# Transformer block with token mixers, gated feed-forward layer and embedding gate

A Trainium2 kernel in Tile, and a series of changes to it. Each change is traced through the code, then its result is given.

The kernel keeps the residual transposed in four `h4` tiles and runs a list `steps`, most of which multiply one four-row weight slab with activation tiles on TensorE. `load_slab` runs up to two steps ahead: it brings the slab into `raw`, and ScalarE and VectorE split it into a rounded part `whi` and a remainder `wlo`, as `split` does for activations. Products accumulate in the `mm` PSUM banks, and the `evac` functions combine them with normalisation factors, gates and residuals on VectorE and ScalarE. Convolution, pooling and the mixers' own normalisation chains are deferred into `bg` and `fill` and traced by `pump`, between steps or from `flush`. All buffers are pool tiles with a fixed slot count per tag, and the tracked reads and writes of each tile order the engines.

## The inputs

The reference program's inputs, by name, type and shape:

~~~text
x: float32 [1, 256, 2048]
p: float32 [1, 1, 256, 256]
norm_mix_g: float32 [1, 2048]
w_in: float32 [1, 2048, 4096]
sgu_ln_g: float32 [1, 4, 128]
sgu_ln_b: float32 [1, 4, 128]
sgu_w: float32 [1, 4, 128, 128]
sgu_b: float32 [1, 4, 128]
sc_conv_w: float32 [1, 3, 512]
cf_conv_w: float32 [1, 31, 512]
cf_conv_b: float32 [1, 512]
cf_ln_g: float32 [1, 512]
cf_ln_b: float32 [1, 512]
pool_w: float32 [1, 4, 128, 128]
pool_scale: float32 [1, 512]
w_out: float32 [1, 2048, 2048]
norm_ffn_g: float32 [1, 2048]
w_gate: float32 [1, 2048, 5632]
w_up: float32 [1, 2048, 5632]
w_down: float32 [1, 5632, 2048]
norm_ple_g: float32 [1, 2048]
w_ple_gate: float32 [1, 2048, 2048]
w_ple_proj: float32 [1, 256, 2048]
final_norm_g: float32 [2048]
~~~

## The kernel

This version passes the check below.

~~~python
from collections import deque
from contextlib import ExitStack
import concourse.bass as bass
import concourse.tile as tile
from concourse import mybir
from concourse.masks import make_identity
from concourse._compat import with_exitstack
F32 = mybir.dt.float32
F32R = mybir.dt.float32r
I32 = mybir.dt.int32
AF = mybir.ActivationFunctionType
ALU = mybir.AluOpType
P = 128
T = 256
TT = T // P
D = 2048
KD = D // P
GW = 512
HEADS = 4
CONF = 31
PLE = 256
EPS = 1e-6
POOLS = (2, 4, 8, 16)
PADC = CONF - 1
PADP = 16
FFN_CUTS = (3, 3, 3, 2)
AHEAD = 2
X_SQUARES = 4
CONV_DVE = 5
BUDGET = 2.4
BUDGET_OUT = 2.6
OVERDRAFT = 2.0
WARM = 8
_SECTIONS = (
    ("g_mix", 16), ("g_ffn", 16), ("g_ple", 16), ("g_fin", 16),
    ("cf_b", 4), ("cf_g", 4), ("cf_lb", 4), ("pool_s", 4), ("sgu_g", 4),
    ("sc_w", 12), ("cf_w", 4 * CONF),
)
_AT, _n = {}, 0
for _name, _w in _SECTIONS:
    _AT[_name] = _n
    _n += _w
NPAR = _n
@with_exitstack
def trunk(ctx: ExitStack, tc: tile.TileContext, xT, pT, par, w_in, sgu_wT, sgu_lb, sgu_b,
          pool_w, w_out, w_gate, w_up, w_down, w_pg, w_pp, g_last, outT, out_last):
    nc = tc.nc
    PS = bass.MemoryType.PSUM
    const = ctx.enter_context(tc.tile_pool(name="const", bufs=1))
    hp_ = ctx.enter_context(tc.tile_pool(name="resid", bufs=1))
    asp = ctx.enter_context(tc.tile_pool(name="asp", bufs=28))
    rawp = ctx.enter_context(tc.tile_pool(name="rawp", bufs=3))
    wsp = ctx.enter_context(tc.tile_pool(name="wsp", bufs=6))
    work = ctx.enter_context(tc.tile_pool(name="work", bufs=1))
    mm = ctx.enter_context(tc.tile_pool(name="mm", bufs=6, space=PS))
    aux = ctx.enter_context(tc.tile_pool(name="aux", bufs=2, space=PS))
    def act(out, in_, func=AF.Copy, bias=0.0, scale=1.0):
        nc.scalar.activation(out, in_, func, bias=bias, scale=scale)
    def tt(out, a, b, op):
        nc.vector.tensor_tensor(out=out, in0=a, in1=b, op=op)
    def ts(out, a, s1, op0, s2=None, op1=ALU.bypass):
        nc.vector.tensor_scalar(out=out, in0=a, scalar1=s1, scalar2=s2, op0=op0, op1=op1)
    def stt(out, a, s, b, op0, op1):
        nc.vector.scalar_tensor_tensor(out=out, in0=a, scalar=s, in1=b, op0=op0, op1=op1)
    def short():
        return work.tile([P, T], F32, tag="short", name="short", bufs=9)
    def duo(pad=PADP):
        return work.tile([P, 2, PADP + T], F32, tag="duo", name="duo", bufs=5)[:, :, PADP - pad:]
    def long_duo(pad=0):
        t = work.tile([P, 2, PADC + T], F32, tag="long_duo", name="long_duo", bufs=6)
        return t[:, :, PADC - pad:]
    def both(row):
        return row.rearrange("p (a t) -> p a t", a=1).broadcast_to([P, 2, T])
    def wide():
        return work.tile([P, 512], F32, tag="wide", name="wide", bufs=4)
    def bank():
        return mm.tile([P, 512], F32, tag="mm", name="ps_mm")
    def wk(tag, n=T, bufs=2):
        return work.tile([P, n], F32, tag=tag, name=tag, bufs=bufs)
    def split(src, scale=None):
        a = asp.tile([P, 2, T], F32R, tag="a", name="a")
        hi = a[:, 0, :]
        if scale is None:
            act(hi, src)
            tt(a[:, 1, :], src, hi.bitcast(F32), ALU.subtract)
        else:
            act(hi, src, scale=scale)
            stt(a[:, 1, :], src, scale, hi.bitcast(F32), ALU.mult, ALU.subtract)
        return a
    def rsqrt(v, n, tag):
        y = wk(tag + "y", n)
        a = wk(tag + "a", n)
        q = wk(tag + "q", n)
        ts(y.bitcast(I32), v.bitcast(I32), -0.5, ALU.mult, float(0x5F3759DF), ALU.add)
        ts(a, v, -0.5, ALU.mult)
        for _ in range(3):
            if n > TT:
                tt(q, y, y, ALU.mult)
                tt(q, q, a, ALU.mult)
            else:
                for i in range(n):
                    c = slice(i, i + 1)
                    stt(q[:, c], y[:, c], a[:, c], y[:, c], ALU.mult, ALU.mult)
            stt(y, q, 1.5, y, ALU.add, ALU.mult)
        return y
    prm = const.tile([P, NPAR], F32, name="prm")
    def col(name, j):
        return prm[:, _AT[name] + j:_AT[name] + j + 1]
    ones = const.tile([P, P], F32, name="ones")
    nc.vector.memset(ones, 1.0)
    act(const.tile([P, 1], F32, name="warm"), ones[:, 0:1], AF.Sigmoid)
    ps_warm = aux.tile([P, 512], F32, tag="aux", name="ps_warm")
    for _ in range(WARM):
        nc.tensor.matmul(ps_warm[:, :P], ones, ones, start=True, stop=True)
    ident = const.tile([P, P], F32, name="ident")
    make_identity(nc, ident)
    ones_r = const.tile([P, P], F32R, name="ones_r")
    act(ones_r, ones)
    h4 = [hp_.tile([P, 4, T], F32, name=f"h{i}") for i in range(KD // 4)]
    h = [h4[k // 4][:, k % 4, :] for k in range(KD)]
    pp = [None] * KD
    def bcast_rows(col_tile, n=TT):
        dg = work.tile([P, 2, T], F32R, tag="dg", name="dg", bufs=1)
        for t in range(n):
            hi, lo = dg[:, 0, t * P:(t + 1) * P], dg[:, 1, t * P:(t + 1) * P]
            act(hi, ident, scale=col_tile[:, t:t + 1])
            stt(lo, ident, col_tile[:, t:t + 1], hi.bitcast(F32), ALU.mult, ALU.subtract)
        def rows():
            ps = aux.tile([P, 512], F32, tag="aux", name="ps_bc")[:, :n * P]
            nc.tensor.matmul(ps, ones_r, dg[:, 0, :n * P], start=True, stop=False)
            nc.tensor.matmul(ps, ones_r, dg[:, 1, :n * P], start=False, stop=True)
            return ps
        return rows
    def token_sums(x):
        ps = aux.tile([P, 512], F32, tag="aux", name="ps_sum")
        for t in range(TT):
            nc.tensor.matmul(ps[:, t:t + 1], x[:, t * P:(t + 1) * P], ones[:, 0:1],
                             start=True, stop=True)
        return ps[:, :TT]
    def rms(acc):
        v = wk("rv", TT)
        ts(v, token_sums(acc), 1.0 / D, ALU.mult, EPS, ALU.add)
        r_tok = rsqrt(v, TT, "rs")
        rows = bcast_rows(r_tok)
        def second():
            r = wk("r")
            act(r, rows())
            return r
        return r_tok, second
    def square(j, acc):
        if j == 0:
            act(acc, h[0], AF.Square)
        else:
            sq = short()
            act(sq, h[j], AF.Square)
            tt(acc, acc, sq, ALU.add)
    steps = []
    now, credit = [0], [0]
    bg, fill = [], deque()
    def load_slab(i, w, k0, nk, cols, hold=False):
        n = sum(c for _, c in cols)
        raw = rawp.tile([P, 4, 512], F32, tag="raw", name="raw")
        def load(s, e):
            src = w[(k0 + s) * P:(k0 + e) * P, :]
            if len(cols) == 1:
                c0 = cols[0][0]
                nc.sync.dma_start(
                    out=raw[:, s:e, :n],
                    in_=src.rearrange("(k p) n -> p k n", p=P)[:, :, c0:c0 + n])
            else:
                (c0, cn), b = cols[0], cols[0][0] // GW
                for k in range(s, e):
                    nc.sync.dma_start(
                        out=raw[:, k, :n].rearrange("p (b c) -> p b c", b=2),
                        in_=src[(k - s) * P:(k - s + 1) * P, :].rearrange("p (b c) -> p b c", c=GW)[
                            :, b:b + 2, c0 % GW:c0 % GW + cn])
        def load_x(s, e):
            nc.sync.dma_start(
                out=h4[i][:, s:e, :],
                in_=xT.rearrange("(k p) t -> p k t", p=P)[:, 4 * i + s:4 * i + e, :])
        if hold:
            load(0, nk)
            parts = []
            for s in range(nk):
                hi = asp.tile([P, 2, T], F32R, tag="a", name="hold_hi").rearrange("p a t -> p (a t)")
                lo = asp.tile([P, 2, T], F32R, tag="a", name="hold_lo").rearrange("p a t -> p (a t)")
                act(hi, raw[:, s, :])
                tt(lo, raw[:, s, :], hi.bitcast(F32), ALU.subtract)
                parts.append((hi, lo))
            return parts
        step = 1 if i == 0 else 2 if i < KD // 4 else nk
        for s in range(0, nk, step):
            load(s, s + step)
            if i < KD // 4:
                load_x(s, s + step)
            if i == s == 0:
                nc.sync.dma_start(out=prm, in_=par)
        parts = []
        half = 1 if i == 0 else 2
        for s in range(0, nk, half):
            if i < KD // 4:
                for k in range(4 * i + s, 4 * i + s + half):
                    xs.append(split(h[k], col("g_mix", k)))
            hi = wsp.tile([P, 2, 512], F32R, tag="whi", name="whi")
            lo = wsp.tile([P, 2, 512], F32R, tag="wlo", name="wlo")
            e = min(half, nk - s)
            act(hi[:, :e, :n], raw[:, s:s + e, :n])
            tt(lo[:, :e, :n], raw[:, s:s + e, :n], hi[:, :e, :n].bitcast(F32), ALU.subtract)
            parts += [(hi[:, j, :], lo[:, j, :]) for j in range(e)]
        if X_SQUARES <= i < X_SQUARES + KD // 4:
            x = h4[i - X_SQUARES]
            for q in range(2):
                sq = sums1 if i == X_SQUARES and q == 0 else duo(0)
                act(sq, x[:, 2 * q:2 * q + 2, :], AF.Square)
                if sq is not sums1:
                    tt(sums1, sums1, sq, ALU.add)
            if i == X_SQUARES + 3:
                tt(acc1, sums1[:, 0, :], sums1[:, 1, :], ALU.add)
        return parts
    def defer(cost, fn, wait=0):
        bg.append((now[0] + wait, cost, fn))
    def pump(n):
        credit[0] += n
        while credit[0] > -OVERDRAFT:
            i = next((i for i, x in enumerate(bg) if x[0] <= now[0]), None)
            if i is not None:
                _, cost, fn = bg.pop(i)
            elif fill and credit[0] > 0:
                cost, fn = fill.popleft()
            else:
                credit[0] = min(credit[0], 0.0)
                return
            fn()
            credit[0] -= cost
    def spend(cost):
        credit[0] -= cost
    def flush():
        while bg or fill:
            now[0] += 0 if any(x[0] <= now[0] for x in bg) else 1
            pump(1e9)
        credit[0] = 0
    def group(w, cols, k0s, acts, evac, budget=0.0, hooks=None, wide_out=False, ms=None):
        n = sum(c for _, c in cols) // P
        ps, begun = [], set()
        def body(i, k0, nk, parts):
            last = i == len(k0s) - 1
            if i == 0:
                ps.extend(bank() for _ in range(n if wide_out else n // 2))
            tiles = acts(i)
            def product(m, j, low, first=False, final=False):
                c, a = slice(m * P, (m + 1) * P), tiles[j]
                w = parts[j][low][:, c]
                if wide_out:
                    o, r = ((ps[m][:, T:], a[:, 0, :]) if low
                            else (ps[m], a.rearrange("p a t -> p (a t)")))
                    nc.tensor.matmul(o, w, r, start=first, stop=final)
                    return
                o = ps[m // 2][:, m % 2 * T:(m % 2 + 1) * T]
                nc.tensor.matmul(o, w, a[:, 0, :], start=first, stop=final and low == 1)
                if not low:
                    nc.tensor.matmul(o, w, a[:, 1, :], start=False, stop=final)
            order = list(ms or range(n))
            if not last:
                runs = [[(m, j) for m in order] for j in range(nk)]
            else:
                runs = [[(m, j) for j in range(nk)] for m in order]
            for q, run_ in enumerate(runs):
                parity = q % 2 if i or not last else 0
                for low in ((0, 1), (1, 0))[parity]:
                    for m, j in run_:
                        b = m if wide_out else m // 2
                        st = b not in begun
                        begun.add(b)
                        sp = (last and j == nk - 1 and low == 1 - parity
                              and (wide_out or m % 2 == 1))
                        product(m, j, low, st, sp)
                if last:
                    m = order[q]
                    if wide_out:
                        evac(m, ps[m])
                    elif m % 2:
                        evac(m // 2, ps[m // 2].rearrange("p (a t) -> p a t", a=2))
            for f in (hooks or {}).get(i, ()):
                f()
        for i, (k0, nk) in enumerate(k0s):
            steps.append(((w, k0, nk, cols), lambda p, i=i, k0=k0, nk=nk: body(i, k0, nk, p), budget))
    def paired(evac):
        held = {}
        def f(m, ps):
            p = m // 2
            if p not in held:
                held[p] = duo(0)
            z = held[p][:, m % 2, :]
            act(z, ps[:, T:])
            tt(z, ps[:, :T], z, ALU.add)
            spend(0.45)
            if m % 2:
                evac(p, held[p])
        return f
    def token_products(ps, t, tiles, parts, start, stop, x=slice(0, 512)):
        c = slice(t * P, (t + 1) * P)
        for j, (a, (whi, wlo)) in enumerate(zip(tiles, parts)):
            nc.tensor.matmul(ps, a[:, 0, c], whi[:, x], start=start and j == 0, stop=False)
            nc.tensor.matmul(ps, a[:, 0, c], wlo[:, x], start=False, stop=False)
            nc.tensor.matmul(ps, a[:, 1, c], whi[:, x], start=False,
                             stop=stop and j == len(tiles) - 1)
    def run():
        ready = deque()
        for i, (_, body, budget) in enumerate(steps):
            while len(ready) <= AHEAD and i + len(ready) < len(steps):
                slab = steps[i + len(ready)][0]
                ready.append(load_slab(i + len(ready), *slab) if slab else None)
            now[0] = i
            body(ready.popleft())
            pump(budget)
    xs = []
    acc1, sums1 = wk("acc", bufs=2), duo(0)
    full = [(i, 4) for i in range(0, KD, 4)]
    r1 = r1sq = r_tok1 = None
    small = {}
    def load_small():
        wm = const.tile([P, HEADS, P], F32, name="wmT")
        nc.sync.dma_start(out=wm, in_=sgu_wT.rearrange("h s t -> s h t"))
        lnb = wide().rearrange("p (h d) -> p h d", h=HEADS)
        nc.sync.dma_start(
            out=lnb, in_=sgu_lb.rearrange("(o h) d -> o h d", o=1).broadcast_to([P, HEADS, P]))
        bsb = const.tile([P, HEADS, P], F32, name="bsb")
        nc.sync.dma_start(
            out=bsb, in_=sgu_b.rearrange("(o h) d -> o h d", o=1).broadcast_to([P, HEADS, P]))
        plw = const.tile([P, HEADS, P], F32, name="plw")
        nc.sync.dma_start(out=plw, in_=pool_w.rearrange("g c d -> c g d"))
        nc.gpsimd.affine_select(out=wm, in_=wm, compare_op=ALU.is_ge, fill=0.0, base=0,
                                pattern=[[0, HEADS], [1, P]], channel_multiplier=-1)
        act(wm, wm, scale=0.5)
        rec = const.tile([P, PADP], F32, name="rec")
        nc.gpsimd.iota(rec, pattern=[[1, PADP]], base=1, channel_multiplier=0,
                       allow_small_or_imprecise_dtypes=True)
        nc.vector.reciprocal(out=rec, in_=rec)
        small.update(wm=wm, bsb=bsb, plw=plw, rec=rec)
        def bias():
            ps = aux.tile([P, 512], F32, tag="aux", name="ps_b").rearrange("p (h t) -> p h t", h=HEADS)
            for hd in range(HEADS):
                nc.tensor.matmul(ps[:, hd, :], lnb[:, hd, :], wm[:, hd, :], start=True, stop=True)
            stt(bsb, bsb, 0.5, ps, ALU.mult, ALU.add)
        defer(0.6, bias, 3)
    mix = [None] * KD
    sig_c, hc, cv2 = {}, {}, {}
    def evac_c(q):
        def f(p, ps):
            spend(0.9)
            z = duo(0)
            tt(z, ps, both(r1), ALU.mult)
            if p == 1:
                act(z, z, AF.Sigmoid)
                sig_c[q] = z
                return
            hc[q] = long_duo(PADC)
            nc.gpsimd.memset(hc[q][:, :, :PADC], 0.0)
            tt(hc[q][:, :, PADC:], z, sig_c[q], ALU.mult)
            fill.append((0.0, lambda: conv0(q)))
            for k in range(1, CONF):
                fill.append((0.6 if k % CONV_DVE else 0.8, lambda k=k: conv(q, k)))
        return f
    def conv0(q):
        cv2[q] = work.tile([P, 2, T], F32, tag="cv", name="cv", bufs=2)
        for a in range(2):
            i = 2 * q + a
            act(cv2[q][:, a, :], hc[q][:, a, :T], AF.Identity, bias=col("cf_b", i), scale=col("cf_w", i))
    def conv(q, k):
        by_act = k % CONV_DVE
        prod = duo(0) if by_act else None
        for a in range(2):
            i = 2 * q + a
            x, w = hc[q][:, a, k:k + T], col("cf_w", k * 4 + i)
            if by_act:
                act(prod[:, a, :], x, scale=w)
            else:
                stt(cv2[q][:, a, :], x, w, cv2[q][:, a, :], ALU.mult, ALU.add)
        if by_act:
            tt(cv2[q], cv2[q], prod, ALU.add)
        if k == CONF - 1 and q == 1:
            defer(0.6, c_mean, 1)
    def total(s, a, b):
        tt(s, a, b, ALU.add)
        tt(s[:, 0, :], s[:, 0, :], s[:, 1, :], ALU.add)
        return s[:, 0, :]
    def c_mean():
        mean = wk("cm", TT)
        ts(mean, token_sums(total(duo(0), cv2[0], cv2[1])), 1.0 / GW, ALU.mult)
        rows = bcast_rows(mean)
        defer(1.4, lambda: c_centre(rows), 1)
    def c_centre(rows):
        mean = both(rows())
        sqs = []
        for q in range(2):
            tt(cv2[q], cv2[q], mean, ALU.subtract)
            sqs.append(duo(0))
            act(sqs[q], cv2[q], AF.Square)
        defer(1.5, lambda: c_var(sqs), 1)
    def c_var(sqs):
        v = wk("cvv", TT)
        ts(v, token_sums(total(sqs[0], *sqs)), 1.0 / GW, ALU.mult, EPS, ALU.add)
        rows = bcast_rows(rsqrt(v, TT, "rs"))
        defer(4.0, lambda: c_out(rows), 1)
    def c_out(rows):
        r = both(rows())
        for q in range(2):
            tt(cv2[q], cv2[q], r, ALU.mult)
            y, sg = duo(0), duo(0)
            for a in range(2):
                i = 2 * q + a
                act(y[:, a, :], cv2[q][:, a, :], AF.Identity, bias=col("cf_lb", i),
                    scale=col("cf_g", i))
            act(sg, y, AF.Sigmoid)
            tt(y, y, sg, ALU.mult)
            for a in range(2):
                mix[8 + 2 * q + a] = split(y[:, a, :])
    def gelu2(z, s, g):
        act(s, z, AF.Square)
        act(s, s, AF.Identity, bias=1.0, scale=0.044715)
        tt(s, s, z, ALU.mult)
        act(s, s, AF.Tanh, scale=0.7978845608028654)
        stt(g, s, 1.0, z, ALU.add, ALU.mult)
    xn = {}
    def group_v(budget, hooks):
        ps = []
        def body(k0, parts):
            if k0 == 0:
                ps.extend(bank() for _ in range(TT))
            for t in range(TT):
                token_products(ps[t], t, xs[k0:k0 + 4], parts, k0 == 0, k0 + 4 == KD)
                if t and k0 // 4 in hooks:
                    hooks[k0 // 4]()
                if k0 + 4 == KD:
                    spend(1.3)
                    z = wide()
                    act(z, ps[t], scale=r_tok1[:, t:t + 1])
                    xn[t] = wide()
                    gelu2(z, wide(), xn[t])
                    defer(1.7, lambda t=t: v_stats(t))
        for k0 in range(0, KD, 4):
            steps.append(((w_in, k0, 4, [(GW, GW)]), lambda p, k0=k0: body(k0, p), budget))
    def v_stats(t):
        st = wk("vst", HEADS * 6).rearrange("p (a s) -> p a s", s=6)
        mv = wk("vmv", HEADS * 2).rearrange("p (a s) -> p a s", s=2)
        for hd in range(HEADS):
            nc.vector.bn_stats(out=st[:, hd, :], in_=xn[t][:, hd * P:(hd + 1) * P])
        for hd in range(HEADS):
            nc.vector.bn_aggr(out=mv[:, hd, :], in_=st[:, hd, :])
        v = wk("vvar", HEADS)
        ts(v, mv[:, :, 1], 4 * EPS, ALU.add)
        rs = rsqrt(v, HEADS, "vr")
        nm = wk("vnm", HEADS)
        stt(nm, mv[:, :, 0], -1.0, rs, ALU.mult, ALU.mult)
        for hd in range(HEADS):
            c = slice(hd * P, (hd + 1) * P)
            act(xn[t][:, c], xn[t][:, c], AF.Identity, bias=nm[:, hd:hd + 1],
                scale=rs[:, hd:hd + 1])
    def evac_u(p, ps):
        spend(2.0)
        z, u = duo(0), long_duo()
        tt(z, ps, both(r1), ALU.mult)
        gelu2(z, duo(0), u)
        defer(2.0, lambda: sgu(p, u), 1)
    def sgu(p, u):
        sp = aux.tile([P, 512], F32, tag="aux", name="ps_sp").rearrange(
            "p (m a t) -> p m a t", m=2, a=TT)
        o = duo(0)
        for a in range(2):
            m = 2 * p + a
            for t in range(TT):
                nc.tensor.matmul(sp[:, a, t, :], xn[t][:, m * P:(m + 1) * P], small["wm"][:, m, :],
                                 start=True, stop=True)
        for a in range(2):
            m = 2 * p + a
            b3 = small["bsb"][:, m:m + 1, :].broadcast_to([P, TT, P])
            stt(o[:, a, :].rearrange("p (a t) -> p a t", a=TT), sp[:, a], col("sgu_g", m), b3,
                ALU.mult, ALU.add)
        tt(o, o, u, ALU.mult)
        for a in range(2):
            mix[2 * p + a] = split(o[:, a, :])
    hb, cb = {}, {}
    def evac_bh(p, ps):
        spend(0.6)
        hb[p] = long_duo()
        tt(hb[p], ps, both(r1sq), ALU.mult)
    def evac_bc(p, ps):
        spend(0.6)
        q = duo(2)
        nc.gpsimd.memset(q[:, :, :2], 0.0)
        tt(q[:, :, 2:], ps, hb[p], ALU.mult)
        def finish():
            cb[p] = long_duo()
            for a in range(2):
                c = cb[p][:, a, :]
                act(c, q[:, a, :T], scale=col("sc_w", 2 * p + a))
                for k in (1, 2):
                    stt(c, q[:, a, k:k + T], col("sc_w", 4 * k + 2 * p + a), c, ALU.mult, ALU.add)
            tt(cb[p], cb[p], both(r1), ALU.mult)
        defer(2.2, finish)
    def evac_bb(p, ps):
        spend(1.3)
        if p not in cb:
            flush()
        o = duo(0)
        tt(o, ps, cb[p], ALU.mult)
        for a in range(2):
            mix[4 + 2 * p + a] = split(o[:, a, :])
    def evac_d(p, ps):
        spend(0.6)
        z = duo()
        nc.gpsimd.memset(z[:, :, :PADP], 0.0)
        tt(z[:, :, PADP:], ps, both(r1), ALU.mult)
        defer(2.0 + p, lambda: pool(p, z))
    def pool(p, z):
        out = duo(0)
        for a in range(2):
            w, d, s = POOLS[2 * p + a], 1, z[:, a, :]
            sums = [duo()[:, 0, :], duo()[:, 0, :]] if w > 2 else []
            while d < w:
                last = 2 * d == w
                n = out[:, a, :] if last else sums[0]
                lo = PADP if last else 2 * d
                tt(n if last else n[:, lo:], s[:, lo:], s[:, lo - d:PADP + T - d], ALU.add)
                s, d = n, 2 * d
                sums.reverse()
            s = out[:, a, :]
            stt(s[:, :w], s[:, :w], float(w), small["rec"][:, :w], ALU.mult, ALU.mult)
            stt(s, s, 1.0 / w, z[:, a, PADP:], ALU.mult, ALU.subtract)
        def project():
            po = aux.tile([P, 512], F32, tag="aux", name="ps_po")
            for a in range(2):
                nc.tensor.matmul(po[:, a * T:(a + 1) * T], small["plw"][:, 2 * p + a, :],
                                 out[:, a, :], start=True, stop=True)
            for a in range(2):
                m = 2 * p + a
                mix[12 + m] = split(po[:, a * T:(a + 1) * T], col("pool_s", m))
        defer(0.8, project, 1)
    CA, CG = 5 * GW, 6 * GW
    x4 = lambda i: xs[4 * i:4 * i + 4]
    late = []
    first = {}
    def evac_first(p, ps):
        late.append((p, ps))
    def stats_first():
        nonlocal r_tok1
        r_tok1, first["second"] = rms(acc1)
    def rest_first():
        nonlocal r1, r1sq
        r1 = const.tile([P, T], F32, name="r1")
        act(r1, first["second"]())
        r1sq = const.tile([P, T], F32, name="r1sq")
        act(r1sq, r1, AF.Square)
        for p, ps in late:
            evac_c(0)(p, ps)
        load_small()
    group(w_in, [(CA, 256), (CG, 256)], full, x4, paired(evac_first), ms=(2, 3, 0, 1), wide_out=True)
    group_v(BUDGET, {1: stats_first, 2: rest_first})
    group(w_in, [(CA + 256, 256), (CG + 256, 256)], full, x4, paired(evac_c(1)), BUDGET, ms=(2, 3, 0, 1), wide_out=True)
    group(w_in, [(0, GW)], full, x4, paired(evac_u), BUDGET, wide_out=True)
    group(w_in, [(7 * GW, GW)], full, x4, paired(evac_d), BUDGET, wide_out=True)
    group(w_in, [(2 * GW, GW)], full, x4, paired(evac_bh), BUDGET, wide_out=True)
    group(w_in, [(4 * GW, GW)], full, x4, paired(evac_bc), BUDGET, wide_out=True)
    group(w_in, [(3 * GW, GW)], full, x4, paired(evac_bb), BUDGET, wide_out=True)
    stats = {}
    def stats_hooks(acc, key):
        def one():
            stats[key] = rms(acc)
        def two():
            stats[key] = stats[key][0], stats[key][1]()
        return one, two
    def add_residual(j, ps):
        tt(h[j], ps[:, :T], h[j], ALU.add)
        tt(h[j], ps[:, T:], h[j], ALU.add)
    hs = [None] * KD
    acc2 = wk("acc", bufs=2)
    def out_group(g, order):
        last = order[-1] == 2
        def ev(m, ps):
            spend(0.9 + 0.75 * last)
            j = 4 * g + m
            add_residual(j, ps)
            if last:
                hs[j] = split(h[j], col("g_ffn", j))
                square(j, acc2)
        def tiles(i):
            k = 4 * order[i]
            if any(t is None for t in mix[k:k + 4]):
                flush()
            return mix[k:k + 4]
        group(w_out, [(g * GW, GW)], [(4 * k, 4) for k in order], tiles, ev, BUDGET_OUT,
              wide_out=True)
    for k_order in ((0, 3, 1), (2,)):
        for g in range(4):
            out_group(g, k_order)
    hs2 = [None] * KD
    acc3 = wk("acc", bufs=2)
    def ffn(g0, ng, final):
        acts = []
        gs = {}
        def ev_gate(m, ps):
            l = short()
            act(l, ps[:, T:])
            z = short()
            tt(z, ps[:, :T], l, ALU.add)
            tt(z, z, stats["ffn"][1], ALU.mult)
            s = short()
            act(s, z, AF.Sigmoid)
            tt(s, s, stats["ffn"][1], ALU.mult)
            gs[m] = short()
            tt(gs[m], z, s, ALU.mult)
        def ev_up(m, ps):
            l = short()
            act(l, ps[:, T:])
            o = short()
            tt(o, ps[:, :T], l, ALU.add)
            tt(o, o, gs[m], ALU.mult)
            acts.append(split(o))
        h4s = lambda i: hs[4 * i:4 * i + 4]
        for g in range(g0, g0 + ng):
            group(w_gate, [(g * GW, GW)], full, h4s, ev_gate, wide_out=True,
                  hooks={i + 1: [f] for i, f in enumerate(stats_hooks(acc2, "ffn"))}
                  if g == 0 else None)
            group(w_up, [(g * GW, GW)], full, h4s, ev_up, wide_out=True)
        for g in range(4):
            def ev(m, ps, g=g):
                j = 4 * g + m
                add_residual(j, ps)
                if final:
                    hs2[j] = split(h[j], col("g_ple", j))
                    square(j, acc3)
            group(w_down, [(g * GW, GW)], [(4 * g0 + k, 4) for k in range(0, 4 * ng, 4)],
                  lambda i: acts[4 * i:4 * i + 4], ev, wide_out=True,
                  hooks={0: [(lambda: load_p()) if g == 2 else (lambda: p_tiles(0))]}
                  if final and g > 1 else None)
    g0 = 0
    for ng in FFN_CUTS:
        ffn(g0, ng, g0 + ng == sum(FFN_CUTS))
        g0 += ng
    psp = []
    def p_tiles(i):
        if not psp:
            for k in range(PLE // P):
                psp.append(split(pk[0][:, k, :]))
        return psp
    def evac_p(g):
        def f(p, ps):
            pp2 = long_duo()
            act(pp2, ps)
            pp[4 * g + 2 * p:4 * g + 2 * p + 2] = [pp2[:, a, :] for a in range(2)]
        return f
    pp_last = [None] * TT
    def p_last(parts):
        a = p_tiles(0)
        for t in range(TT):
            ps = bank()
            token_products(ps, t, a, parts, True, True)
            pp_last[t] = wide()
            act(pp_last[t], ps)
    pk = []
    def load_p():
        pk.append(duo(0))
        nc.sync.dma_start(out=pk[0], in_=pT.rearrange("(k p) t -> p k t", p=P))
    ple_stats = stats_hooks(acc3, "ple")
    for g in range(3):
        group(w_pp, [(g * GW, GW)], [(0, 2)], p_tiles, evac_p(g),
              hooks={0: [ple_stats[0]]} if g == 2 else None)
    steps.append(((w_pp, 0, 2, [(3 * GW, GW)]), p_last, 0.0))
    acc4 = wk("acc", bufs=2)
    h_last, base, g_row = [None] * TT, [], []
    def load_g():
        t = asp.tile([P, 2, T], F32R, tag="a", name="g_row").bitcast(F32)
        g_row.append(t.rearrange("p a t -> p (a t)"))
        nc.sync.dma_start(out=g_row[0], in_=g_last.broadcast_to([P, GW]))
    def turn(t):
        ps = aux.tile([P, 512], F32, tag="aux", name="ps_turn")
        for m in range(4):
            nc.tensor.transpose(ps[:, m * P:(m + 1) * P], h[12 + m][:, t * P:(t + 1) * P], ident)
        h_last[t] = wide()
        act(h_last[t], ps)
    def base_sums():
        base.append(wk("base", TT, bufs=1))
        ts(base[0], token_sums(acc4), 1.0 / D, ALU.mult, EPS, ALU.add)
    waiting = []
    def gated():
        if waiting:
            j, z = waiting.pop()
            tt(z, z, pp[j], ALU.mult)
            tt(h[j], h[j], z, ALU.add)
            square(j, acc4)
            act(h[j], h[j], scale=col("g_fin", j))
    for g in range(3):
        def ev(m, ps, g=g):
            z, l = short(), short()
            act(l, ps[:, T:])
            tt(z, ps[:, :T], l, ALU.add)
            tt(z, z, stats["ple"][1], ALU.mult)
            act(z, z, AF.Sigmoid)
            gated()
            waiting.append((4 * g + m, z))
            if m == 3:
                gated()
        def ev2(p, ps, g=g):
            z = duo(0)
            tt(z, ps, both(stats["ple"][1]), ALU.mult)
            act(z, z, AF.Sigmoid)
            for a in range(2):
                waiting.append((4 * g + 2 * p + a, z[:, a, :]))
                gated()
        hooks = {0: [ple_stats[1], load_g], 1: [lambda: turn(0)], 2: [lambda: turn(1)]}
        group(w_pg, [(g * GW, GW)], full, lambda i: hs2[4 * i:4 * i + 4], (ev, ev, ev2)[g],
              wide_out=g < 2, hooks=hooks if g == 0 else None)
    held, out_rest = [], []
    outT3 = outT.rearrange("(k p) t -> p k t", p=P)
    z_last, zg_last, part = [None] * TT, [None] * TT, [None] * TT
    def gate_last(t, q, ps):
        if q == 0:
            z_last[t] = asp.tile([P, 2, T], F32R, tag="a", name="z_last").bitcast(F32)
            zg_last[t] = wide()
            part[t] = wk("part", 2)
        z, x = z_last[t][:, q, :], slice(q * T, (q + 1) * T)
        act(z, ps, AF.Sigmoid, scale=stats["ple"][0][:, t:t + 1])
        tt(z, z, pp_last[t][:, x], ALU.mult)
        tt(z, z, h_last[t][:, x], ALU.add)
        nc.scalar.activation(short(), z, AF.Square, scale=D ** -0.5,
                             accum_out=part[t][:, q:q + 1])
        tt(zg_last[t][:, x], z, g_row[0][:, x], ALU.mult)
        if q == 0:
            tt(part[t][:, 0:1], part[t][:, 0:1], base[0][:, t:t + 1], ALU.add)
    def finish(t):
        c = slice(t * P, (t + 1) * P)
        v = wk("rv", TT)[:, :1]
        tt(v, part[t][:, 0:1], part[t][:, 1:2], ALU.add)
        r = rsqrt(v, 1, "rs")
        dg = wk("dg_last", P, bufs=1)
        ts(dg, ident, r, ALU.mult)
        for q in range(2):
            x = slice(q * T, (q + 1) * T)
            act(zg_last[t][:, x], zg_last[t][:, x], scale=r)
            nc.sync.dma_start(out=out_last[c, x], in_=zg_last[t][:, x])
        def rest():
            ps_r = aux.tile([P, 512], F32, tag="aux", name="ps_bc")[:, :P]
            nc.tensor.matmul(ps_r, ones, dg, start=True, stop=True)
            for i, (k, n) in enumerate(((0, 2), (2, 2), (4, 4), (8, 2), (10, 2))):
                o = h4[k // 4][:, k % 4:k % 4 + n, c]
                tt(o, o, ps_r.rearrange("p (a t) -> p a t", a=1).broadcast_to([P, n, P]), ALU.mult)
                (nc.scalar, nc.sync)[i % 2].dma_start(out=outT3[:, k:k + n, c], in_=o)
        return rest
    ps_a = []
    def last_a(i):
        def body(parts):
            held.append(parts)
            if i == 0:
                ps_a.append(bank())
            token_products(ps_a[0], 0, hs2[4 * i:4 * i + 4], parts, i == 0, i == 3)
            if i == 3:
                base_sums()
                for q in range(2):
                    gate_last(0, q, ps_a[0][:, q * T:(q + 1) * T])
                out_rest.append(finish(0))
        return body
    def last_b(q):
        def body(parts):
            ps = bank()[:, :T]
            for i in range(4):
                token_products(ps, 1, hs2[4 * i:4 * i + 4], held[i], i == 0, i == 3,
                               slice(q * T, (q + 1) * T))
            gate_last(1, q, ps)
            if q:
                out_rest.append(finish(1))
            out_rest[-1]()
        return body
    for i in range(4):
        steps.append(((w_pg, 4 * i, 4, [(3 * GW, GW)], i < 1), last_a(i), 0.0))
    for q in range(2):
        steps.append((None, last_b(q), 0.0))
    run()
def kernel(x, p, norm_mix_g, w_in, sgu_ln_g, sgu_ln_b, sgu_w, sgu_b, sc_conv_w,
           cf_conv_w, cf_conv_b, cf_ln_g, cf_ln_b, pool_w, pool_scale, w_out,
           norm_ffn_g, w_gate, w_up, w_down, norm_ple_g, w_ple_gate, w_ple_proj,
           final_norm_g):
    import numpy as np
    import concourse.bacc as bacc
    from concourse.bass_utils import run_bass_kernel_spmd
    def c(a):
        return np.ascontiguousarray(np.asarray(a))
    def channels(a):
        return np.asarray(a).reshape(-1, P).T
    small = {
        "g_mix": norm_mix_g, "g_ffn": norm_ffn_g, "g_ple": norm_ple_g, "g_fin": final_norm_g,
        "cf_b": cf_conv_b, "cf_g": cf_ln_g, "cf_lb": cf_ln_b, "pool_s": pool_scale,
        "sgu_g": sgu_ln_g, "sc_w": sc_conv_w, "cf_w": cf_conv_w,
    }
    par = np.concatenate([channels(small[n]) for n, _ in _SECTIONS], axis=1)
    arrays = {
        "xT": c(np.asarray(x)[0].T), "pT": c(np.asarray(p)[0, 0].T), "par": c(par),
        "w_in": c(w_in)[0], "sgu_wT": c(np.asarray(sgu_w)[0].transpose(0, 2, 1)),
        "sgu_lb": c(sgu_ln_b)[0], "sgu_b": c(sgu_b)[0], "pool_w": c(pool_w)[0],
        "w_out": c(w_out)[0], "w_gate": c(w_gate)[0], "w_up": c(w_up)[0],
        "w_down": c(w_down)[0], "w_pg": c(w_ple_gate)[0], "w_pp": c(w_ple_proj)[0],
        "g_last": c(final_norm_g)[None, D - GW:],
    }
    nc = bacc.Bacc("TRN2", target_bir_lowering=False, num_devices=1)
    args = [nc.dram_tensor(n, a.shape, mybir.dt.from_np(a.dtype), kind="ExternalInput").ap()
            for n, a in arrays.items()]
    args.append(nc.dram_tensor("outT", (D - GW, T), F32, kind="ExternalOutput").ap())
    args.append(nc.dram_tensor("out_last", (T, GW), F32, kind="ExternalOutput").ap())
    with tile.TileContext(nc) as tc:
        trunk(tc, *args)
    r = run_bass_kernel_spmd(nc, [arrays], core_ids=[0])
    out = r.results[0]
    return np.concatenate([out["outT"].T, out["out_last"]], axis=1)[None]
~~~

## The check

Each version is built for the chip and then run in the instruction-level simulator with its race detector on. The run must end, and the outputs must be finite and agree with the reference within bounds. A version can fail by a data race (a PSUM bank conflict among them), a semaphore race, a deadlock, NaN or inf, wrong values, a read of memory that it has not written, or a refusal by the build. The simulator fills memory that was never written with NaN and refuses most reads of bytes that still belong to an earlier tile. Tile gives a tile its slot at its first write; tiles of one tag take their slots in the order in which the code first writes them, while other ready work may be reordered; a deadlock over slots is found when the kernel is built.

## Change 1, to the kernel above

~~~diff
--- before.py
+++ after.py
@@ -50,7 +50,7 @@
     hp_ = ctx.enter_context(tc.tile_pool(name="resid", bufs=1))
     asp = ctx.enter_context(tc.tile_pool(name="asp", bufs=28))
     rawp = ctx.enter_context(tc.tile_pool(name="rawp", bufs=3))
-    wsp = ctx.enter_context(tc.tile_pool(name="wsp", bufs=6))
+    wsp = ctx.enter_context(tc.tile_pool(name="wsp", bufs=3))
     work = ctx.enter_context(tc.tile_pool(name="work", bufs=1))
     mm = ctx.enter_context(tc.tile_pool(name="mm", bufs=6, space=PS))
     aux = ctx.enter_context(tc.tile_pool(name="aux", bufs=2, space=PS))
~~~

The change cuts the `wsp` pool from six buffers to three, so the tags `whi` and `wlo` have three slots each. Two things are to be checked: whether slab 0, which takes four one-row tiles per tag, can get its fourth slot, and whether the weight tiles that `held` keeps from `last_a` for `last_b` can all be written and read with three slots per tag.

Slab 0 has `half = 1`, so it writes four tiles per tag, and the fourth waits for the slot of row 0. Its reader is step 0, where `last` is false and `runs` is ordered by `j`. The eight products with `j == 0` read only `xs[0]` and the two row-0 tiles. They need nothing from row 3, so they finish and give both slots back. Every later slab writes at most two tiles per tag.

In the last group, slab 0 is loaded with `hold`, so its eight tiles come from `asp`. Slabs 1 to 3 write six tiles per tag, each read by one `last_a` body and by both `last_b` bodies. The readers accumulate in three `mm` banks: `ps_a[0]` and one `bank()` for each `q`. With slab 1 in two slots and half of slab 2 in the third, the products of `held[0]` and `held[1]` into all three banks are ready, and none reads another bank. Scheduled ahead of those of `held[2]`, they free two slots, for the rest of slab 2 and half of slab 3. Slab 2's reads free the next, so no circle closes.

Verdict: it passes the check.

Result: the version passed the check.

## Change 2, to the kernel above

~~~diff
--- before.py
+++ after.py
@@ -26,9 +26,9 @@
 FFN_CUTS = (3, 3, 3, 2)
 AHEAD = 2
 X_SQUARES = 4
-CONV_DVE = 5
-BUDGET = 2.4
-BUDGET_OUT = 2.6
+CONV_DVE = 8
+BUDGET = 2.8
+BUDGET_OUT = 2.8
 OVERDRAFT = 2.0
 WARM = 8
 _SECTIONS = (
@@ -108,6 +108,8 @@
         return prm[:, _AT[name] + j:_AT[name] + j + 1]
     ones = const.tile([P, P], F32, name="ones")
     nc.vector.memset(ones, 1.0)
+    mean_of = const.tile([P, P], F32, name="mean_of")
+    nc.gpsimd.memset(mean_of, 1.0 / GW)
     act(const.tile([P, 1], F32, name="warm"), ones[:, 0:1], AF.Sigmoid)
     ps_warm = aux.tile([P, 512], F32, tag="aux", name="ps_warm")
     for _ in range(WARM):
@@ -195,18 +197,17 @@
                 load_x(s, s + step)
             if i == s == 0:
                 nc.sync.dma_start(out=prm, in_=par)
-        parts = []
-        half = 1 if i == 0 else 2
-        for s in range(0, nk, half):
+        hi = wsp.tile([P, 4, 512], F32R, tag="whi", name="whi")
+        lo = wsp.tile([P, 4, 512], F32R, tag="wlo", name="wlo")
+        some = 1 if i == 0 else 2 if i < KD // 4 else 4
+        for s in range(0, nk, some):
+            e = min(s + some, nk)
             if i < KD // 4:
-                for k in range(4 * i + s, 4 * i + s + half):
+                for k in range(4 * i + s, 4 * i + e):
                     xs.append(split(h[k], col("g_mix", k)))
-            hi = wsp.tile([P, 2, 512], F32R, tag="whi", name="whi")
-            lo = wsp.tile([P, 2, 512], F32R, tag="wlo", name="wlo")
-            e = min(half, nk - s)
-            act(hi[:, :e, :n], raw[:, s:s + e, :n])
-            tt(lo[:, :e, :n], raw[:, s:s + e, :n], hi[:, :e, :n].bitcast(F32), ALU.subtract)
-            parts += [(hi[:, j, :], lo[:, j, :]) for j in range(e)]
+            act(hi[:, s:e, :n], raw[:, s:e, :n])
+            tt(lo[:, s:e, :n], raw[:, s:e, :n], hi[:, s:e, :n].bitcast(F32), ALU.subtract)
+        parts = [(hi[:, j, :], lo[:, j, :]) for j in range(nk)]
         if X_SQUARES <= i < X_SQUARES + KD // 4:
             x = h4[i - X_SQUARES]
             for q in range(2):
@@ -239,7 +240,8 @@
             now[0] += 0 if any(x[0] <= now[0] for x in bg) else 1
             pump(1e9)
         credit[0] = 0
-    def group(w, cols, k0s, acts, evac, budget=0.0, hooks=None, wide_out=False, ms=None):
+    def group(w, cols, k0s, acts, evac, budget=0.0, hooks=None, wide_out=False, ms=None,
+              early=False):
         n = sum(c for _, c in cols) // P
         ps, begun = [], set()
         def body(i, k0, nk, parts):
@@ -260,26 +262,27 @@
                 if not low:
                     nc.tensor.matmul(o, w, a[:, 1, :], start=False, stop=final)
             order = list(ms or range(n))
-            if not last:
-                runs = [[(m, j) for m in order] for j in range(nk)]
+            by_k = [(m, j) for j in range(nk) for m in order]
+            by_m = [(m, j) for m in order for j in range(nk)]
+            if early and not last:
+                todo = [(m, j, low) for j in range(nk) for low in ((0, 1), (1, 0))[j % 2]
+                        for m in order]
+            elif not last:
+                todo = [(m, j, low) for low in ((0, 1), (1, 0))[i % 2] for m, j in by_k]
             else:
-                runs = [[(m, j) for j in range(nk)] for m in order]
-            for q, run_ in enumerate(runs):
-                parity = q % 2 if i or not last else 0
-                for low in ((0, 1), (1, 0))[parity]:
-                    for m, j in run_:
-                        b = m if wide_out else m // 2
-                        st = b not in begun
-                        begun.add(b)
-                        sp = (last and j == nk - 1 and low == 1 - parity
-                              and (wide_out or m % 2 == 1))
-                        product(m, j, low, st, sp)
-                if last:
-                    m = order[q]
-                    if wide_out:
-                        evac(m, ps[m])
-                    elif m % 2:
-                        evac(m // 2, ps[m // 2].rearrange("p (a t) -> p a t", a=2))
+                head = [(m, 0, 0) for m in order] if i == 0 else []
+                todo = head + [(m, j, 1) for m, j in by_k]
+                todo += [(m, j, 0) for m, j in by_m if (m, j, 0) not in head]
+            for m, j, low in todo:
+                b = m if wide_out else m // 2
+                st = b not in begun
+                begun.add(b)
+                done = last and j == nk - 1 and not low
+                product(m, j, low, st, done and (wide_out or m % 2 == 1))
+                if done and wide_out:
+                    evac(m, ps[m])
+                elif done and m % 2:
+                    evac(m // 2, ps[m // 2].rearrange("p (a t) -> p a t", a=2))
             for f in (hooks or {}).get(i, ()):
                 f()
         for i, (k0, nk) in enumerate(k0s):
@@ -385,9 +388,11 @@
         tt(s[:, 0, :], s[:, 0, :], s[:, 1, :], ALU.add)
         return s[:, 0, :]
     def c_mean():
-        mean = wk("cm", TT)
-        ts(mean, token_sums(total(duo(0), cv2[0], cv2[1])), 1.0 / GW, ALU.mult)
-        rows = bcast_rows(mean)
+        t = total(duo(0), cv2[0], cv2[1])
+        def rows():
+            ps = aux.tile([P, 512], F32, tag="aux", name="ps_mean")[:, :T]
+            nc.tensor.matmul(ps, mean_of, t, start=True, stop=True)
+            return ps
         defer(1.4, lambda: c_centre(rows), 1)
     def c_centre(rows):
         mean = both(rows())
@@ -554,7 +559,8 @@
         for p, ps in late:
             evac_c(0)(p, ps)
         load_small()
-    group(w_in, [(CA, 256), (CG, 256)], full, x4, paired(evac_first), ms=(2, 3, 0, 1), wide_out=True)
+    group(w_in, [(CA, 256), (CG, 256)], full, x4, paired(evac_first), ms=(2, 3, 0, 1), wide_out=True,
+          early=True)
     group_v(BUDGET, {1: stats_first, 2: rest_first})
     group(w_in, [(CA + 256, 256), (CG + 256, 256)], full, x4, paired(evac_c(1)), BUDGET, ms=(2, 3, 0, 1), wide_out=True)
     group(w_in, [(0, GW)], full, x4, paired(evac_u), BUDGET, wide_out=True)
~~~

The change retunes the pacing constants, widens the `whi` and `wlo` tiles to four rows, reorders the products in `group`, and takes the convolution mean by a matmul with `mean_of`. Two things are to be checked: whether the pools fit in SBUF with six `wsp` buffers of the new shape per tag, and whether `t` in `c_mean` can keep its `duo` slot until `rows` reads it.

The new `hi` and `lo` tiles are `[P, 4, 512]` in F32R, 8,192 bytes per partition each. `wsp` has `bufs=6` and two tags, so it takes 12 × 8,192 = 98,304 bytes, or 96 KiB. `asp` takes 28 × 2,048 bytes = 56 KiB, `rawp` 3 × 8,192 = 24 KiB and `resid` 4 × 4,096 = 16 KiB. These four sum to 192 KiB. The Trainium skill's page on SBUF gives about 208 KiB usable per partition, so 16 KiB remain for `const` and `work`.

In `work`, `short` takes 9 × 1,024 bytes, `duo` 5 × 2,176, `long_duo` 6 × 2,304 and `wide` 4 × 2,048. Those four tags alone are 42,112 bytes, about 41 KiB, so `work` cannot be placed even before `const` is counted.

`t` holds one of the five `duo` slots, and its reader is the matmul in `rows`, which `c_centre` calls ahead of its own `duo(0)` tiles. That sharing of slots is never reached: the slots lie in `work`, which has no room in SBUF, and the build refuses the kernel.

Verdict: the build refuses it.

Result: the version was refused by the build.

~~~text
ValueError: Not enough space for pool "work" with 52.59375 kb per partition, max_allocated=0 in MemoryType.SB. There was 4.875 kb per partition left
  Pool allocated at kernel.py:54
  line 815, in kernel: trunk(tc, *args)
~~~

## Change 3, to the kernel above

~~~diff
--- before.py
+++ after.py
@@ -241,41 +241,29 @@
         credit[0] = 0
     def group(w, cols, k0s, acts, evac, budget=0.0, hooks=None, wide_out=False, ms=None):
         n = sum(c for _, c in cols) // P
-        ps, begun = [], set()
+        ps = []
         def body(i, k0, nk, parts):
             last = i == len(k0s) - 1
             if i == 0:
                 ps.extend(bank() for _ in range(n if wide_out else n // 2))
             tiles = acts(i)
-            def product(m, j, low, first=False, final=False):
+            mj = [(m, j) for m in ms or range(n) for j in range(nk)]
+            for m, j in mj if last else sorted(mj, key=lambda x: x[1]):
                 c, a = slice(m * P, (m + 1) * P), tiles[j]
-                w = parts[j][low][:, c]
+                whi, wlo = parts[j][0][:, c], parts[j][1][:, c]
+                st = i == j == 0 and (wide_out or m % 2 == 0)
+                sp = last and j == nk - 1 and (wide_out or m % 2 == 1)
                 if wide_out:
-                    o, r = ((ps[m][:, T:], a[:, 0, :]) if low
-                            else (ps[m], a.rearrange("p a t -> p (a t)")))
-                    nc.tensor.matmul(o, w, r, start=first, stop=final)
-                    return
-                o = ps[m // 2][:, m % 2 * T:(m % 2 + 1) * T]
-                nc.tensor.matmul(o, w, a[:, 0, :], start=first, stop=final and low == 1)
-                if not low:
-                    nc.tensor.matmul(o, w, a[:, 1, :], start=False, stop=final)
-            order = list(ms or range(n))
-            if not last:
-                runs = [[(m, j) for m in order] for j in range(nk)]
-            else:
-                runs = [[(m, j) for j in range(nk)] for m in order]
-            for q, run_ in enumerate(runs):
-                parity = q % 2 if i or not last else 0
-                for low in ((0, 1), (1, 0))[parity]:
-                    for m, j in run_:
-                        b = m if wide_out else m // 2
-                        st = b not in begun
-                        begun.add(b)
-                        sp = (last and j == nk - 1 and low == 1 - parity
-                              and (wide_out or m % 2 == 1))
-                        product(m, j, low, st, sp)
-                if last:
-                    m = order[q]
+                    mmul = [(ps[m], whi, a.rearrange("p a t -> p (a t)")),
+                            (ps[m][:, T:], wlo, a[:, 0, :])]
+                    if sp:
+                        mmul.reverse()
+                else:
+                    o = ps[m // 2][:, m % 2 * T:(m % 2 + 1) * T]
+                    mmul = [(o, whi, a[:, 0, :]), (o, whi, a[:, 1, :]), (o, wlo, a[:, 0, :])]
+                for q, (o, l, r) in enumerate(mmul):
+                    nc.tensor.matmul(o, l, r, start=st and q == 0, stop=sp and q == len(mmul) - 1)
+                if last and j == nk - 1:
                     if wide_out:
                         evac(m, ps[m])
                     elif m % 2:
@@ -284,19 +272,6 @@
                 f()
         for i, (k0, nk) in enumerate(k0s):
             steps.append(((w, k0, nk, cols), lambda p, i=i, k0=k0, nk=nk: body(i, k0, nk, p), budget))
-    def paired(evac):
-        held = {}
-        def f(m, ps):
-            p = m // 2
-            if p not in held:
-                held[p] = duo(0)
-            z = held[p][:, m % 2, :]
-            act(z, ps[:, T:])
-            tt(z, ps[:, :T], z, ALU.add)
-            spend(0.45)
-            if m % 2:
-                evac(p, held[p])
-        return f
     def token_products(ps, t, tiles, parts, start, stop, x=slice(0, 512)):
         c = slice(t * P, (t + 1) * P)
         for j, (a, (whi, wlo)) in enumerate(zip(tiles, parts)):
@@ -554,14 +529,14 @@
         for p, ps in late:
             evac_c(0)(p, ps)
         load_small()
-    group(w_in, [(CA, 256), (CG, 256)], full, x4, paired(evac_first), ms=(2, 3, 0, 1), wide_out=True)
+    group(w_in, [(CA, 256), (CG, 256)], full, x4, evac_first, ms=(2, 3, 0, 1))
     group_v(BUDGET, {1: stats_first, 2: rest_first})
-    group(w_in, [(CA + 256, 256), (CG + 256, 256)], full, x4, paired(evac_c(1)), BUDGET, ms=(2, 3, 0, 1), wide_out=True)
-    group(w_in, [(0, GW)], full, x4, paired(evac_u), BUDGET, wide_out=True)
-    group(w_in, [(7 * GW, GW)], full, x4, paired(evac_d), BUDGET, wide_out=True)
-    group(w_in, [(2 * GW, GW)], full, x4, paired(evac_bh), BUDGET, wide_out=True)
-    group(w_in, [(4 * GW, GW)], full, x4, paired(evac_bc), BUDGET, wide_out=True)
-    group(w_in, [(3 * GW, GW)], full, x4, paired(evac_bb), BUDGET, wide_out=True)
+    group(w_in, [(CA + 256, 256), (CG + 256, 256)], full, x4, evac_c(1), BUDGET, ms=(2, 3, 0, 1))
+    group(w_in, [(0, GW)], full, x4, evac_u, BUDGET)
+    group(w_in, [(7 * GW, GW)], full, x4, evac_d, BUDGET)
+    group(w_in, [(2 * GW, GW)], full, x4, evac_bh, BUDGET)
+    group(w_in, [(4 * GW, GW)], full, x4, evac_bc, BUDGET)
+    group(w_in, [(3 * GW, GW)], full, x4, evac_bb, BUDGET)
     stats = {}
     def stats_hooks(acc, key):
         def one():
@@ -576,20 +551,20 @@
     acc2 = wk("acc", bufs=2)
     def out_group(g, order):
         last = order[-1] == 2
-        def ev(m, ps):
-            spend(0.9 + 0.75 * last)
-            j = 4 * g + m
-            add_residual(j, ps)
+        def ev(p, ps):
+            spend(0.6 + 1.5 * last)
+            o = h4[g][:, 2 * p:2 * p + 2, :]
+            tt(o, ps, o, ALU.add)
             if last:
-                hs[j] = split(h[j], col("g_ffn", j))
-                square(j, acc2)
+                for j in (4 * g + 2 * p, 4 * g + 2 * p + 1):
+                    hs[j] = split(h[j], col("g_ffn", j))
+                    square(j, acc2)
         def tiles(i):
             k = 4 * order[i]
             if any(t is None for t in mix[k:k + 4]):
                 flush()
             return mix[k:k + 4]
-        group(w_out, [(g * GW, GW)], [(4 * k, 4) for k in order], tiles, ev, BUDGET_OUT,
-              wide_out=True)
+        group(w_out, [(g * GW, GW)], [(4 * k, 4) for k in order], tiles, ev, BUDGET_OUT)
     for k_order in ((0, 3, 1), (2,)):
         for g in range(4):
             out_group(g, k_order)
~~~

The change rewrites the product loop of `group`, drops `paired`, and moves the `w_in` and `w_out` groups to half-bank outputs that are evacuated in pairs. Two things are to be checked: whether the one start per shared bank precedes every product of both halves for each `ms` order, and whether the PSUM banks that `late` keeps until `rest_first` leave enough `mm` slots for `group_v`.

On the half-bank path `st` needs `i == j == 0` and an even `m`, and `start=st and q == 0` picks the first of its three products. In a slab that is not last, `sorted` is stable, so at `j == 0` the order is 2, 3, 0, 1 or 0, 1, 2, 3: each even `m` precedes its odd partner. Single-slab groups run all products of an even `m` before those of its odd partner. The Trainium skill's page on PSUM says a start clears the written-bits of the whole bank, and a later product overwrites where the bit is clear, so the odd half's separate columns begin fresh. Tile keeps two TensorE products into one bank of a tile in code order on the queue, so this code order holds. `sp` is set once per bank, at the odd `m`'s last `j`, and the evacuation follows it.

`late` keeps two banks. `group_v` takes `TT` = 2 and the next group `n // 2` = 2, so the six `mm` slots hold all of them. The seventh bank, in the `evac_u` group, waits for `evac_c(0)` to read a `late` bank. That read needs `r1`, which comes from `acc1` through `aux` banks, so no `mm` slot stands in its way.

Verdict: it passes the check.

Result: the version passed the check.
